# Two transformer layers: state-space mixer, latent attention, MLPs and gated embeddings

A Trainium2 kernel in raw Bass, and a series of changes to it. Each change is traced through the code, then its result is given.

The kernel carries 256 tokens through a state-space layer and an attention layer, each followed by an MLP and a gated embedding step. SP loads weight chunks into the eight slots of `raw`; ACT's `split` copies each into `w_hi`, DVE's `rest` subtracts to form `w_lo`, and PE's `chunk` or `narrow_chunk` multiplies high and low parts into the PSUM pairs `acc["A"]` and `acc["B"]`. ACT copies finished sums out, DVE does scaling and residual adds, and Pool computes the inverse roots. All order between engines comes from counting semaphores: `Walk` keeps each engine's expected counts, and PE's `hold` makes a bank's next write wait for the event that frees it.

## The inputs

The reference program's inputs, by name, type and shape:

~~~text
x: float32 [1, 256, 2048]
p: float32 [2, 1, 256, 256]
positions: int32 [1, 256]
ln_mix: float32 [2, 2048]
ln_mlp: float32 [2, 2048]
mlp_w1: float32 [2, 2048, 8192]
mlp_w2: float32 [2, 8192, 2048]
ple_norm: float32 [2, 2048]
ple_gate_w: float32 [2, 2048, 2048]
ple_proj_w: float32 [2, 256, 2048]
ssm_in_w: float32 [1, 2048, 10304]
ssm_conv_w: float32 [1, 4, 6144]
ssm_conv_b: float32 [1, 6144]
ssm_dt_bias: float32 [1, 64]
ssm_a_log: float32 [1, 64]
ssm_d: float32 [1, 64]
ssm_norm: float32 [1, 4096]
ssm_out_w: float32 [1, 4096, 2048]
kv_in_norm: float32 [2048]
w_dkv: float32 [2048, 512]
ckv_norm: float32 [512]
w_kr: float32 [2048, 64]
w_uk: float32 [512, 2048]
w_uv: float32 [512, 2048]
k_nope_norm: float32 [128]
k_rope_norm: float32 [64]
w_dq: float32 [1, 2048, 512]
cq_norm: float32 [1, 512]
w_uq: float32 [1, 512, 3072]
q_nope_norm: float32 [1, 128]
q_rope_norm: float32 [1, 64]
mla_out_w: float32 [1, 2048, 2048]
~~~

## The kernel

This version passes the check below. Parts that the changes do not touch are left out, as marked.

~~~python
import math
from contextlib import ExitStack, contextmanager
import numpy as np
import concourse.bass as bass
from concourse import mybir
F32, F32R, BF16, I32 = mybir.dt.float32, mybir.dt.float32r, mybir.dt.bfloat16, mybir.dt.int32
ALU, ACT, AX = mybir.AluOpType, mybir.ActivationFunctionType, mybir.AxisListType
P = 128
TOK, NT = 256, 2
D = 2048
KT = D // P
D_FF = 4 * D
PLE = 256
EPS = 1e-6
D_INNER, HEADS, HDIM, GROUPS, STATE, CONV_W = 2 * D, 64, 64, 8, 128, 4
GW = D_INNER // GROUPS
GH = HEADS // GROUPS
GN = GROUPS * STATE
CONV_TILES = (D_INNER + 2 * GN) // P
COL_Z, COL_X, COL_B = 0, D_INNER, 2 * D_INNER
COL_DT = 2 * D_INNER + 2 * GN
MH, NOPE, ROPE, VH, LORA = 16, 128, 64, 128, 512
QH = NOPE + ROPE
HALF = ROPE // 2
QUADS, QUAD = 4, 4
THETA = 10000.0
SCALE = float(QH) ** -0.5
NB = D // 512
RAW, SPL = 8, 4
MASKED = -1e30
TINY = 1e-30
CHUNK = 64
SCRATCH = 8960
Q2 = QUAD * QH - 512
STAT = 80
PI_IN = 3.1415925
HADDS = 2 * (4 * NB + NB) + (GROUPS + 1) * NB
V_MIX, V_MLP, V_PLE, V_KVIN, V_CKV, V_CQ, V_KN, V_QN = 0, 32, 64, 96, 112, 116, 120, 121
V_CONV = 128
V_SSM = 384
V_ROWS = (V_QN + 1, P, (CONV_W + 1) * CONV_TILES - P, D_INNER // P)
DT, DA, NCS, WGT, SKIP = 0, 2, 4, 6, 8
class Walk:
# ... lines 44 to 49 left out
    def tick(self, name):
        k = self.k.get(name, 0)
        self.k[name] = k + 1
        return k
    def now(self, name, less=0):
        return self.at(name, self.k.get(name, 0) - less)
    def skip(self, name, n=1):
        self.k[name] = self.k.get(name, 0) + n
# ... lines 58 to 73 left out
MLP_ROUND = {"G": 64, "act": 4, "ahi": 4, "Tu": 4, "r": 4, "sq": 4, "hadd": 4, "dv": 0, "ac": 0}
SSD_ROUND = {"G": 24, "hadd": 4, "act": 1, "ahi": 1, "gp": 1, "gc": 1, "Tb": 1, "xd": 1, "seg": 2, "ex": 2,
             "Tcb": 1, "off": 1, "mm": 1, "Ty": 1, "yg": 1, "ys": 1, "yr": 1, "yn": 1, "Tyt": 1, "tm": 1,
             "xr": 1, "sz": 1, "Tc": 1, "c0": 1, "cv": 1, "si": 1, "dv": 5, "ac": 0}
QUAD_ROUND = {"G": 8, "ev": 4, "st": 2, "qrs": 2, "qn": 1, "kn": 1, "qrot": 1, "hs": 2, "Tq": 3, "qt": 3, "sc": 4, "mx": 4, "pe": 4,
              "pn": 4, "Tpt": 4, "ptc": 4, "To": 4, "ahi": 4, "act": 4, "dv": 8, "ac": 0}
def trunk_kernel(nc, x, p, positions, ln_mix, ln_mlp, mlp_w1, mlp_w2, ple_norm, ple_gate_w, ple_proj_w,
# ... lines 81 to 84 left out
    with ctx:
        def sb(name, shape, dt=F32):
            return ctx.enter_context(nc.sbuf_tensor(name, shape, dt))
        def sem(name):
            return ctx.enter_context(nc.semaphore(name))
        NH = NT * QUAD
# ... lines 91 to 111 left out
        def part(*shape):
            n, a = math.prod(shape), at[0]
            at[0] += n
            assert at[0] <= SCRATCH, at
            v = scratch[:, a:a + n]
            if len(shape) == 2:
                return v.rearrange("p (a b) -> p a b", a=shape[0])
            if len(shape) == 3:
                return v.rearrange("p (a b c) -> p a b c", a=shape[0], b=shape[1])
            return v
# ... lines 122 to 141 left out
        q8, sq8 = (v.rearrange("p t n -> p (t n)").rearrange("p (n d) -> p n d", d=QH) for v in (qf, sqf))
        ktm, vtm = part(NT, 512), part(NT, 512)
        k_t, q_t = (v[:, :, :].rearrange("p t n -> p (t n)").rearrange("p (a b) -> p a b", a=QUAD)
                    for v in (r_sb, sq_sb))
        qr_t = tmp[:, :, :]
        qrp, kr_t = part(NT * QUAD, P), part(TOK)
        prob = [part(3 * P), part(3 * P)]
        prob_t = part(3 * P)
        kr_tm, krp = part(NT, ROPE), part(NT, P)
        krow_t = sqf[0:ROPE, 0, 0:TOK]
        ksq = part(NT, 512)
        bank = [ctx.enter_context(nc.psum_tensor(f"acc{n}", [P, 512], F32)) for n in range(4)]
        acc = {"A": bank[0:2], "B": bank[2:4]}
        tp = ctx.enter_context(nc.psum_tensor("tp", [P, 4, TOK], F32))
        mid = [ctx.enter_context(nc.psum_tensor(f"mid{n}", [P, 512], F32)) for n in range(2)]
        tflat = tp[:, :, :].rearrange("p a b -> p (a b)")
        ttok = tflat.rearrange("p (t n) -> p t n", t=NT)
        tbank = tflat[:, 0:512]
        dt_t = r_sb[0:HEADS, 0, 0:TOK]
        pairs = lambda v: v[:, :].rearrange("p (a b) -> p a b", a=2)
        first_psum = ((tp[:, 0:2], tp[:, 2:4]), (pairs(mid[0]), pairs(mid[1])),
                      (pairs(bank[2]), pairs(bank[3])), (pairs(bank[0]), pairs(bank[1])))
        first_tmp = (tmp[:, :, :], k_t, q_t, tmp[:, :, :])
        s_raw = [sem(f"loaded{n}") for n in range(RAW)]
        S = {n: sem(n) for n in (
            "hi",
            "lo",
            "used",
# ... lines 170 to 173 left out
            "Tu",
            "Tp",
            "r",
            "sq",
            "hadd",
            "sums",
            "rs",
            "dv", "ac", "po",
            "setup", "vec", "loads", "xin", "pin", "Tv", "vt", "rope_arg", "rope",
            "nt",
            "Tn",
            "dt_x", "dt_e", "dt_u", "dt_ln", "dt_a", "Tcs", "dt_w", "dt_exp",
            "xr",
            "Tc",
            "gc",
            "c0",
            "cv",
            "si",
            "gp",
            "Tb",
# ... lines 194 to 201 left out
            "yg",
            "ys",
            "yr",
            "yn",
            "Tyt",
            "pj",
            "gs",
            "outd",
            "ev",
            "kt",
            "csq",
            "crs",
            "cn",
            "Tkr",
            "krt",
            "hs",
            "st", "qrs",
            "qn", "kn",
            "qrot",
# ... lines 221 to 230 left out
        def c512(start):
            return slice(start, start + 512)
        def row_tiles(weight):
            return weight.rearrange("(r p) n -> p r n", p=P)
        def narrow(v):
            return v.rearrange("p k n -> p (k n)").rearrange("p (k n) -> p k n", n=64)
        @block.sync
        def _(sp):
            w = Walk(sp)
            def load(view, dst=lambda v: v):
                g = w.tick("G")
                if g >= RAW:
                    sp.wait_ge(S["lo"], w.at("G", g - RAW + 1))
                sp.dma_start(dst(raw[:, g % RAW]), view).then_inc(s_raw[g % RAW], 16)
            def unit(weight, cols, r0=0):
                v = row_tiles(weight)
                for k in range(KT // 2):
                    load(v[:, bass.ds(r0 + 2 * k, 2), cols])
# ... lines 249 to 256 left out
            def row128(v):
                return v.rearrange("(a b) -> a b", b=P)
# ... lines 259 to 283 left out
            def mlp(layer):
                up, down = mlp_w1[layer], mlp_w2[layer]
                unit(up, c512(0))
                with w.rounds(3, MLP_ROUND) as q:
                    for j in range(1, 4):
                        unit(up, bass.ds(q * D + 512 * j, 512))
                    for n in range(NB):
                        unit(down, c512(512 * n), q * KT)
                    unit(up, bass.ds(q * D + D, 512))
                for j in range(1, 4):
                    unit(up, c512(3 * D + 512 * j))
                for n in range(NB):
                    unit(down, c512(512 * n), 3 * KT)
            def gates(layer):
                v = row_tiles(ple_proj_w[layer])
                for n in range(NB):
                    load(v[:, :, c512(512 * n)])
                for n in range(NB):
                    unit(ple_gate_w[layer], c512(512 * n))
# ... lines 303 to 308 left out
            def heads(i):
                for col, cols in ((0, 512), (512, Q2)):
                    for k in range(2):
                        load(uq[:, 2 * k:2 * k + 2, bass.ds(i * (QUAD * QH) + col, cols)],
                             lambda v, cols=cols: v[:, :, 0:cols])
                for v in (uk, uv):
                    for k in range(2):
                        load(v[:, 2 * k:2 * k + 2, bass.ds(i * 512, 512)])
# ... lines 317 to 329 left out
        def _(pool):
            w = Walk(pool)
            def own(ins):
                ins.then_inc(S["po"], 1)
                w.tick("po")
                pool.wait_ge(S["po"], w.now("po"))
            values = (-0.5, EPS, 1.0 / D, 1.0 / LORA, 1.0 / NOPE, 1.0 / ROPE)
            for n, v in enumerate(values):
# ... lines 338 to 355 left out
            last.then_inc(S["setup"], 1)
            def root(src, n, dst):
                m = dst.shape[1]
                own(pool.tensor_tensor(dst, src, power[:, values.index(1.0 / n), 0:m], ALU.mult))
                own(pool.tensor_tensor(dst, dst, power[:, 1, 0:m], ALU.add))
                return pool.tensor_tensor(dst, dst, power[:, 0, 0:m], ALU.pow)
            def stream_root(n):
                pool.wait_ge(S["sums"], (n + 1) * NB)
                s = ssq[:, n]
                own(pool.tensor_tensor(s[:, :, 0:2], s[:, :, 0:2], s[:, :, 2:4], ALU.add))
                own(pool.tensor_tensor(rstd[:, n], s[:, :, 0], s[:, :, 1], ALU.add))
                root(rstd[:, n], D, rstd[:, n]).then_inc(S["rs"], 1)
            stream_root(0)
            pool.wait_ge(S["vt"], 1)
            pool.wait_ge(S["dt_exp"], 1)
            pool.wait_ge(S["si"], 4)
            with w.rounds(GROUPS, {"po": 2}) as i:
                pool.wait_ge(S["cv"], i + 4)
                pool.tensor_copy(gcv, taps_t[:, :, bass.ds(i * 4, 4)]).then_inc(S["gc"], 1)
                pool.wait_ge(S["tm"], i + NB)
                pool.tensor_copy(bg, bct[:, :, bass.ds(i, 1), :].rearrange("p a o t -> p (a o) t"))
                pool.tensor_copy(hqg, hq[:, :, bass.ds(i * GH, GH)])
# ... lines 378 to 386 left out
            pool.wait_ge(S["csq"], 3)
            root(small[:, 4:6], ROPE, small[:, 10:12]).then_inc(S["crs"], 1)
            q4 = qf.rearrange("p t (n d) -> p t n d", d=QH)
            qrp4 = qrp.rearrange("p (t n) d -> p t n d", t=NT)
# ... lines 391 to 411 left out
            for n in range(NB):
                pool.wait_ge(S["hadd"], HADDS - NB + 1 + n)
                pool.dma_start(o[:, :, c512(512 * n)], h[:, :, c512(512 * n)]).then_inc(S["outd"], 16)
            pool.wait_ge(S["outd"], 16 * NB)
        @block.scalar
        def _(act):
            w = Walk(act)
            def own(ins):
                ins.then_inc(S["ac"], 1)
                w.tick("ac")
                act.wait_ge(S["ac"], w.now("ac"))
            def split(cols=512):
                g = w.tick("G")
                act.wait_ge(s_raw[g % RAW], w.at("G", g, RAW) * 16 + 16)
                if g >= SPL:
                    act.wait_ge(S["used"], w.at("G", g - SPL + 1))
                act.activation(w_hi[:, g % SPL, :, 0:cols], raw[:, g % RAW, :, 0:cols], ACT.Copy)\
                    .then_inc(S["hi"], 1)
            def unit(jobs=None, halves=8, cols=512):
                before = w.k.get("G", 0)
                for n in range(halves):
                    split(cols)
                    for job in (jobs or {}).get(n, ()):
                        job(before)
            def take(dst, pair, signal, func=ACT.Copy, n=None, late=0, root=None):
                def job(before):
                    act.wait_ge(S["used"], w.at("G", before + late))
                    for t in range(NT):
                        scale = 1.0 if n is None else rstd[:, n, t:t + 1]
                        last = act.activation(dst(t), acc[pair][t][:, 0:dst(t).free_size()], func, scale=scale)
                    w.tick(signal)
                    last.then_inc(S[signal], 1)
                return job
            def act_hi(dst, src=None, event=None):
                def job(before=None):
                    name = event or "tm"
                    act.wait_ge(S[name], w.at(name, w.tick(name) + 1))
                    w.tick("ahi")
                    act.activation(dst, tmp[:, :, :] if src is None else src, ACT.Copy)\
                        .then_inc(S["ahi"], 1)
                return job
            def squares(src, dst, signal):
                if "junk" in w.busy:
                    name, k = w.busy["junk"]
                    act.wait_ge(S[name], w.at(name, k))
                w.busy["junk"] = signal, w.tick(signal) + 1
                for t in range(NT):
                    last = act.activation(junk[:, t, 0:src(t).free_size()], src(t), ACT.Square, accum_out=dst(t))
                last.then_inc(S[signal], 1)
            def sums(n, blk, event="hadd"):
                def job(before=None):
                    if event == "hadd":
                        act.wait_ge(S["hadd"], w.at("hadd", w.tick("hadd") + 1))
                    squares(lambda t: h[:, t, c512(512 * blk)], lambda t: ssq[:, n, t, blk:blk + 1], "sums")
                return job
            def tiles(dst, blk):
                return dst[0][:, 4 * blk:4 * blk + 4]
            for t in range(NT):
                act.dma_start(h[:, t], x[0, t * P:(t + 1) * P, :]).then_inc(S["xin"], 16)
            for n, v in enumerate((ssm_dt_bias[0], ssm_a_log[0], ssm_d[0], q_rope_norm[0], k_rope_norm)):
                act.dma_start(bc[:, n], v.partition_broadcast(P)).then_inc(S["loads"], 16)
            act.dma_start(pos_i[:, :], positions[0].rearrange("(t p) -> p t", p=P),
                          allow_slow_non_contiguous=True).then_inc(S["loads"], 16)
            act.wait_ge(S["xin"], 16 * NT)
            for blk in range(NB):
                act_hi(tiles(xa, blk), first_tmp[blk])()
            split()
            for blk in range(NB):
                sums(0, blk, None)()
            def take_narrow(dst, pair, late=1):
                def job(before):
                    act.wait_ge(S["used"], before + late)
                    act.activation(dst, acc[pair][0][0:HEADS, 0:TOK], ACT.Copy).then_inc(S["nt"], 1)
                return job
            def rope_sines(before):
                act.wait_ge(S["rope_arg"], 1)
                act.activation(sin[:, :, :], ang, ACT.Sin)
                act.activation(cos[:, :, :], turns, ACT.Sin).then_inc(S["rope"], 1)
                act.wait_ge(S["rs"], 1)
            def softplus(before):
                act.wait_ge(S["dt_x"], 1)
                act.activation(pad[1], pad[1], ACT.Exp)
                act.activation(bc[:, 1], bc[:, 1], ACT.Exp).then_inc(S["dt_e"], 1)
                act.wait_ge(S["dt_u"], 1)
                act.activation(pad[3], pad[2], ACT.Ln).then_inc(S["dt_ln"], 1)
            def weights(before):
                act.wait_ge(S["dt_w"], 1)
                act.activation(hq[:, WGT:WGT + 2], pad[0], ACT.Exp).then_inc(S["dt_exp"], 1)
            def rows_out(pair, after_x=False):
                rows = take(lambda t: r_sb[:, t], pair, "xr", n=0)
                def job(before):
                    if after_x:
                        act.wait_ge(S["Tb"], w.at("Tb", w.tick("Tb") + 1))
                    rows(before)
                return job
            def conv_first(taps):
                def job(before=None):
                    act.wait_ge(S["Tc"], w.at("Tc", w.tick("Tc") + 1))
                    if taps is gcv:
                        act.wait_ge(S["gc"], w.at("gc", w.tick("gc") + 1))
                    for j in range(4):
                        last = act.activation(tmp[:, j], tp[:, j], ACT.Identity,
                                              scale=taps[:, CONV_W - 1, j:j + 1],
                                              bias=taps[:, CONV_W, j:j + 1])
                    w.tick("c0")
                    last.then_inc(S["c0"], 1)
                return job
            def conv_silu(dst):
                def job(before=None):
                    act.wait_ge(S["cv"], w.at("cv", w.tick("cv") + 1))
                    w.tick("si")
                    act.activation(dst, tmp[:, :, :], ACT.Silu).then_inc(S["si"], 1)
                return job
            def decays(b):
                def job(before=None):
                    act.wait_ge(S["seg"], w.at("seg", w.tick("seg") + 1))
                    if b == 0:
                        act.wait_ge(S["gp"], w.at("gp", w.tick("gp") + 1))
                    for n in range(GH):
                        last = act.activation(dec[b][:, n], mid[n // 4][:, P * (n % 4):P * (n % 4) + P],
                                              ACT.Exp, bias=hqg[:, NCS + b, n:n + 1])
                    w.tick("ex")
                    last.then_inc(S["ex"], 1)
                return job
            def cb_between(before=None):
                act.wait_ge(S["Tcb"], w.at("Tcb", w.tick("Tcb") + 1))
                w.tick("off")
                act.activation(cbo, tflat[:, P:2 * P], ACT.Copy).then_inc(S["off"], 1)
            def y_sums(before=None):
                act.wait_ge(S["yg"], w.at("yg", w.tick("yg") + 1))
                squares(lambda t: sq_sb[:, t], lambda t: ysum[:, t:t + 1], "ys")
            gate_z = take(lambda t: sz[:, t], "A", "sz", func=ACT.Silu, n=0)
            def conv_jobs(pair, taps, dst):
                return {3: [rows_out(pair)], 5: [conv_first(taps)], 7: [conv_silu(dst)]}
            static = taps_t[:, :, D_INNER // P:]
            unit({2: [take_narrow(dt_t, "A", 0)], 3: [rope_sines], 5: [softplus]})
            for n in range(4):
                if n == 1:
                    weights(None)
                unit(conv_jobs("BA"[n % 2], static[:, :, 4 * n:4 * n + 4],
                               bct[:, n // 2, 4 * (n % 2):4 * (n % 2) + 4]))
            unit(conv_jobs("B", gcv, xs_t))
            unit({3: [gate_z], 5: [decays(0)], 7: [cb_between]})
            unit({0: [decays(1)], 4: [rows_out("B", True)],
                  7: [y_sums, act_hi(tiles(ya, 0)), conv_first(gcv), conv_silu(xs_t)]})
# ... lines 557 to 565 left out
            def mlp(layer, pp, first):
                n = 1 + 3 * layer
                src = tp[:, :, :]
                def middle(pair, j):
                    return {3: [take(lambda t: r_sb[:, t], pair, "r", ACT.Relu, n)],
                            5: [act_hi(tiles(ya, j), src, "Tu")]}
# ... lines 572 to 586 left out
            def gates(layer, pp):
# ... lines 588 to 592 left out
                    def job(before):
                        if layer and j:
                            act.wait_ge(S["hadd"], w.at("hadd", w.tick("hadd") + 1))
                        take_gate(before)
# ... lines 597 to 607 left out
                        jobs[6] = [sums(n + 1, j), act_hi(tiles(ya, j))]
                    unit(jobs)
                if layer == 0:
                    unit({3: [gate(3)], 6: [sums(n + 1, 3), act_hi(tiles(ya, 3))]})
                else:
                    gate(3)(w.k["G"])
            mlp(0, "BA", {1: [sums(1, 1), act_hi(tiles(xa, 1))], 3: [sums(1, 2), act_hi(tiles(xa, 2))],
                          5: [sums(1, 3), act_hi(tiles(xa, 3))]})
            gates(0, "BA")
            def take_c(dst, pair, col):
                def job(before):
                    act.wait_ge(S["rs"], 4)
                    if pair:
                        take(dst, pair, "ev", n=3)(before)
                        act.wait_ge(S["ev"], w.now("ev"))
                    else:
                        act.wait_ge(S["Tn"], 2)
                        for t in range(NT):
                            last = act.activation(dst(t), tbank[:, t * ROPE:(t + 1) * ROPE], ACT.Copy,
                                                  scale=rstd[:, 3, t:t + 1])
                        last.then_inc(S["kt"], 1)
                        act.wait_ge(S["kt"], 1)
                    squares(dst, lambda t: small[:, col + t:col + t + 1], "csq")
                return job
            unit({0: [act_hi(tiles(xa, 0))], 2: [act_hi(tiles(xa, 1))],
                  3: [take_c(lambda t: r_sb[:, t], "B", 0)],
                  4: [act_hi(tiles(xa, 2))], 6: [act_hi(tiles(xa, 3))]})
            start = w.k["G"]
            split()
            act_hi(tiles(ya, 3))()
            split()
            take_c(lambda t: sq_sb[:, t], "A", 2)(start)
            take_narrow(krow_t, "B")(start)
            split()
            split(Q2)
            take_c(lambda t: kr_tm[:, t], None, 4)(start)
            split(Q2)
            act_hi(tiles(xa, 1))()
            def copied(dst, gain):
                act.wait_ge(S["Tq"], w.at("Tq", w.tick("Tq") + 1))
                w.tick("qt")
                act.activation(dst, tp[:, :, :], ACT.Copy, scale=gain).then_inc(S["qt"], 1)
            def exps(j):
                act.wait_ge(S["mx"], w.at("mx", w.tick("mx") + 1))
                b = STAT + 8 * (j % 2)
# ... lines 653 to 658 left out
            def prob_copy():
                act.wait_ge(S["Tpt"], w.at("Tpt", w.tick("Tpt") + 1))
                w.tick("ptc")
                act.activation(prob_t, tflat[:, 0:3 * P], ACT.Copy).then_inc(S["ptc"], 1)
            def take_heads(start):
                jobs = (take(lambda t: qf[:, t, 0:512], "A", "ev", late=2),
                        take(lambda t: qf[:, t, 512:512 + Q2], "B", "ev", late=4),
                        take(lambda t: ktm[:, t], "A", "ev", late=6), take(lambda t: vtm[:, t], "B", "ev", late=8))
                qa, qb, keys, values = [lambda job=job: job(start) for job in jobs]
                def squared(job, dst, src):
                    def both():
                        job()
                        act.wait_ge(S["ev"], w.now("ev"))
                        w.tick("hs")
                        act.activation(dst, src, ACT.Square).then_inc(S["hs"], 1)
                    return both
                return qa, squared(qb, sqf, qf), squared(keys, ksq, ktm), values
# ... lines 676 to 694 left out
            act.wait_ge(S["Tkr"], 1)
            act.activation(kr_t, tflat[:, 0:TOK], ACT.Copy).then_inc(S["krt"], 1)
            split()
            split()
# ... lines 699 to 716 left out
        def _(dve):
            w = Walk(dve)
            def own(ins):
                ins.then_inc(S["dv"], 1)
                w.tick("dv")
                dve.wait_ge(S["dv"], w.now("dv"))
            def on(event, n=None):
                dve.wait_ge(S[event], w.at(event, w.tick(event) + 1))
            def signal(ins, event):
                w.tick(event)
                ins.then_inc(S[event], 1)
            def rest(cols=512):
                g = w.tick("G")
                dve.wait_ge(S["hi"], w.at("G", g + 1))
                dve.tensor_tensor(w_lo[:, g % SPL, :, 0:cols], raw[:, g % RAW, :, 0:cols],
                                  w_hi[:, g % SPL, :, 0:cols].bitcast(F32), ALU.subtract).then_inc(S["lo"], 1)
            def unit(jobs=None, halves=8, cols=512):
                before = w.k.get("G", 0)
                for n in range(halves):
                    rest(cols)
                    for job in (jobs or {}).get(n, ()):
                        job(before)
            def tiles(dst, blk):
                return dst[0][:, 4 * blk:4 * blk + 4], dst[1][:, 4 * blk:4 * blk + 4]
            def lo(dst, src=None):
                def job(before=None):
                    on("ahi")
                    signal(dve.tensor_tensor(dst[1], tmp[:, :, :] if src is None else src,
                                             dst[0].bitcast(F32), ALU.subtract), "act")
                return job
            def gain(col, event="Th"):
                def job(before=None):
                    on(event)
                    g = gng if col is None else vt[:, col:col + 4]
                    signal(dve.tensor_tensor(tmp[:, :, :], tp[:, :, :],
                                             g.unsqueeze(2).to_broadcast([P, 4, TOK]), ALU.mult), "tm")
                return job
            def add(pair, blk, late=0):
                def job(before):
                    dve.wait_ge(S["used"], w.at("G", before + late))
                    for t in range(NT):
                        v = h[:, t, c512(512 * blk)]
                        last = dve.tensor_tensor(v, acc[pair][t][:, :], v, ALU.add)
                    signal(last, "hadd")
# ... lines 761 to 775 left out
            def first_lo(blk):
                lo(tiles(xa, blk), first_tmp[blk])()
# ... lines 778 to 792 left out
                for bits in (5, 14, 23, 34):
                    c = round(rest_of * 2 ** bits) / 2 ** bits
                    rest_of -= c
                    own(dve.scalar_tensor_tensor(ang, turns, -c, ang, ALU.mult, ALU.add))
                own(dve.tensor_scalar(ang, ang, PI_IN, -PI_IN, ALU.min, ALU.max))
                own(dve.scalar_tensor_tensor(turns, ang, -1.0, ang, ALU.mult, ALU.max))
                dve.tensor_scalar(turns, turns, -1.0, math.pi / 2, ALU.mult, ALU.add).then_inc(S["rope_arg"], 1)
            def dt_row(before):
                dve.wait_ge(S["rs"], 1)
                dve.wait_ge(S["Tn"], 1)
                for t in range(NT):
                    last = dve.scalar_tensor_tensor(pad[0][:, t], tbank[:, t * HEADS:(t + 1) * HEADS], rstd[:, 0, t:t + 1],
                                                    bc[:, 0], ALU.mult, ALU.add)
                own(last)
                dve.scalar_tensor_tensor(pad[1], pad[0], -1.0, pad[0], ALU.mult, ALU.min).then_inc(S["dt_x"], 1)
            def dt_log(before):
                dve.wait_ge(S["dt_e"], 1)
                own(dve.tensor_scalar(pad[2], pad[1], 1.0, None, ALU.add))
                dve.tensor_scalar(hq[:, WGT:WGT + 2], pad[2], -1.0, TINY, ALU.add, ALU.add).then_inc(S["dt_u"], 1)
                dve.wait_ge(S["dt_u"], 1)
                own(dve.reciprocal(hq[:, WGT:WGT + 2], hq[:, WGT:WGT + 2]))
# ... lines 814 to 820 left out
            def dt_sums(before):
# ... lines 822 to 826 left out
                dve.tensor_tensor(pad[0][:, 0], tbank[:, 2 * HEADS:3 * HEADS], hq[:, NCS], ALU.add)
                dve.tensor_copy(pad[0][:, 1], cs[:, 1]).then_inc(S["dt_w"], 1)
            def conv_taps(taps, lags):
                def job(before=None):
                    if lags[0] == 1:
                        on("c0")
                    for d in lags:
                        for j in range(4):
                            v = tmp[:, j, d:TOK]
                            last = dve.scalar_tensor_tensor(v, tp[:, j, 0:TOK - d],
                                                            taps[:, CONV_W - 1 - d, j:j + 1], v,
                                                            ALU.mult, ALU.add)
                        if d < lags[-1]:
                            own(last)
                    if lags[-1] == CONV_W - 1:
                        signal(last, "cv")
                    else:
                        own(last)
                return job
            def heads(v, kind):
                return hqg[:, kind].unsqueeze(2).to_broadcast([P, GH, HDIM])
# ... lines 848 to 857 left out
                def job(before=None):
                    on("ex")
                    if b == 0:
                        on("off")
                    v = tflat[:, 2 * P * b:2 * P * b + P].unsqueeze(1).to_broadcast([P, GH, P])
                    last = dve.tensor_tensor(dec[b], v, dec[b], ALU.mult)
                    if b == 1:
                        signal(last, "mm")
# ... lines 866 to 881 left out
            def y_gain(before=None):
                gain(None, "Tyt")()
# ... lines 884 to 907 left out
            def mlp(layer, pp, first):
                def middle(pair, j):
                    def square(before):
                        on("r")
# ... lines 912 to 928 left out
                    def job(before):
                        on("gs")
                        if j == 0:
                            dve.wait_ge(S["pj"], 4 * layer + 4)
                        own(dve.tensor_tensor(r_sb[:, :, :], r_sb[:, :, :], prj[:, :, c512(512 * j)], ALU.mult))
                        v = h[:, :, c512(512 * j)]
                        signal(dve.tensor_tensor(v, v, r_sb[:, :, :], ALU.add), "hadd")
# ... lines 936 to 953 left out
            kv = lambda j: gain(V_KVIN + 4 * j)
            def normalised(v, col, n):
                dve.wait_ge(S["crs"], n)
                for t in range(NT):
                    last = dve.tensor_scalar(v[:, t], v[:, t], small[:, col + t:col + t + 1], None, ALU.mult)
                return last
            def normal_cq(before):
                normalised(r_sb, 6, 1).then_inc(S["cn"], 1)
            jobs = {n: [kv(n // 2) if n % 2 == 0 else lo(tiles(xa, n // 2))] for n in range(8)}
            jobs[7].append(normal_cq)
# ... lines 964 to 988 left out
            pad_a, pad_b = (v.rearrange("p (a b) -> p a b", a=NT) for v in (pad_a, pad_b))
            rotate(two(krp), two(kr_tm), cos[:, :, :], sin[:, :, :], pad_a, pad_b).then_inc(S["cn"], 1)
            qn = q8[:, :, 0:NOPE]
            k8 = ktm.rearrange("p t n -> p (t n)").rearrange("p (n d) -> p n d", d=NOPE)
# ... lines 993 to 1057 left out
        def _(pe):
            w = Walk(pe)
            def hold(banks, event):
                for b in banks:
                    if b in w.busy:
                        name, k = w.busy[b]
                        pe.wait_ge(S[name], w.at(name, k))
                k = w.tick(event) + 1
                for b in banks:
                    w.busy[b] = event, k
            def on(event):
                pe.wait_ge(S[event], w.at(event + "'", w.tick(event + "'") + 1))
            def chunk(x, tile, pair, first, last, cols=512, view=None, k_n=2, signal=True):
                g = w.tick("G")
                pe.wait_ge(S["lo"], w.at("G", g + 1))
                hi, lo_ = w_hi[:, g % SPL], w_lo[:, g % SPL]
                if view:
                    hi, lo_ = view(hi), view(lo_)
                for k in range(k_n):
                    for t in range(NT):
                        rows = slice(t * P, t * P + P)
                        dst = acc[pair][t][:, 0:cols]
                        xh, xl = x[0][:, tile + k, rows], x[1][:, tile + k, rows]
                        wh, wl = hi[:, k, 0:cols], lo_[:, k, 0:cols]
                        pe.matmul(dst, xh, wh, start=first and k == 0, stop=False)
                        pe.matmul(dst, xh, wl, start=False, stop=False)
                        mm = pe.matmul(dst, xl, wh, start=False, stop=last and k == k_n - 1)
                mm.then_inc(S["used"], 1)
            def narrow_chunk(x, pair, need=0):
                hold(pair, "nt")
                g = w.tick("G")
                pe.wait_ge(S["lo"], g + 1)
                hi, lo_ = narrow(w_hi[:, g % SPL]), narrow(w_lo[:, g % SPL])
                dst = acc[pair][0][0:HEADS, 0:TOK]
                for k in range(KT):
                    if need and k % 4 == 0:
                        pe.wait_ge(S["act"], need + k // 4)
                    pe.matmul(dst, hi[:, k], x[0][:, k], start=k == 0, stop=False)
                    pe.matmul(dst, lo_[:, k], x[0][:, k], start=False, stop=False)
                    mm = pe.matmul(dst, hi[:, k], x[1][:, k], start=False, stop=k == KT - 1)
                mm.then_inc(S["used"], 1)
            def turn_narrow(src, event):
                on("nt")
                hold("T", event)
                for t in range(NT):
                    last = pe.transpose(tbank[:, t * HEADS:(t + 1) * HEADS], src[:, t * P:t * P + P],
                                        ident[0:HEADS, 0:HEADS])
                last.then_inc(S["Tn"], 1)
            def unit(x, pair, event, jobs=None, need=None):
                hold(pair, event)
                for n in range(8):
                    if need and n % 2 == 0:
                        pe.wait_ge(S["act"], w.at("act", need[n // 2]))
                    chunk(x, 2 * n, pair, n == 0, n == 7)
                    for job in (jobs or {}).get(n, ()):
                        job()
            def flip(src, per, n, m):
                for j in range(n):
                    for t in range(m):
                        last = pe.transpose(per(j, t), src(j, t), ident[:, :])
                return last
            def feature(j, t):
                return tp[:, j, t * P:t * P + P]
            def turn_h(blk, updates):
                def job():
                    if updates:
                        pe.wait_ge(S["hadd"], updates)
                    hold("T", "act")
                    flip(lambda j, t: h[:, t, 512 * blk + P * j:512 * blk + P * j + P], feature, 4, NT)\
                        .then_inc(S["Th"], 1)
                return job
# ... lines 1129 to 1134 left out
            pe.wait_ge(S["xin"], 16 * NT)
            for blk in range(NB):
                if blk == 0:
                    hold("T", "act")
                else:
                    w.skip("act")
                src = lambda j, t: h[:, t, 512 * blk + P * j:512 * blk + P * j + P]
                dst = lambda j, t: first_psum[blk][j // 2][:, j % 2, t * P:t * P + P]
                flip(src, dst, 4, NT).then_inc(S["Th"], 1)
            narrow_chunk(xa, "A", 1)
            def cumulative():
                pe.wait_ge(S["dt_a"], 1)
                hold("T", "dt_w")
                for t in range(NT):
                    pe.matmul(tbank[:, t * HEADS:(t + 1) * HEADS], upper[:, :], hq[:, DA + t], start=True, stop=True)
                pe.matmul(tbank[:, NT * HEADS:(NT + 1) * HEADS], upper[:, P - 1:P].to_broadcast([P, P]),
                          hq[:, DA], start=True, stop=True).then_inc(S["Tcs"], 1)
            def turn_rows():
                on("xr")
                hold("T", "cv")
                flip(lambda j, t: r_sb[:, t, P * j:P * j + P], feature, 4, NT).then_inc(S["Tc"], 1)
            def turn_back():
                on("si")
# ... lines 1158 to 1161 left out
                def job():
                    if b == 0:
                        on("gp")
                    hold("M", "ex")
                    for m in range(2):
                        pe.matmul(mid[m][:, :], identb[:, :], maskb[:, :].unsqueeze(1).to_broadcast([P, 4, P]),
                                  start=True, stop=False)
                        for n in range(4):
                            a = hqg[:, DA + b, 4 * m + n:4 * m + n + 1].to_broadcast([P, P])
                            last = pe.matmul(mid[m][:, n * P:n * P + P], a, upper[:, :], start=False, stop=n == 3)
                    last.then_inc(S["seg"], 1)
# ... lines 1173 to 1190 left out
            def out_piece(jobs, pairs):
                pe.wait_ge(S["act"], w.now("act"))
                for n in range(NB):
                    hold(pairs[n % 2], "hadd")
                    for k in range(2):
                        chunk(ya, 2 * k, pairs[n % 2], k == 0, k == 1)
                        for job in jobs.get(2 * n + k, ()):
                            job()
            pe.wait_ge(S["setup"], 2)
            unit(xa, "B", "xr", {1: [lambda: turn_narrow(dt_t, "dt_x")]})
            for n in range(3):
                unit(xa, "AB"[n % 2], "xr", {0: [cumulative], 1: [turn_rows]} if n == 0 else {1: [turn_rows]})
            unit(xa, "B", "xr", {1: [turn_rows]})
            w.skip("si'", 4)
            unit(xa, "A", "sz", {1: [turn_rows]})
            unit(xa, "B", "xr", {0: [turn_back], 1: [exponents(0)], 3: [c_b], 4: [exponents(1)], 7: [y_products]})
            unit(xa, "A", "sz", {4: [turn_y], 6: [turn_rows]})
            with w.rounds(GROUPS - 2, SSD_ROUND):
                out_piece({1: [turn_back], 2: [exponents(0)], 4: [c_b], 5: [exponents(1)]}, "BA")
# ... lines 1210 to 1214 left out
            def needs(posted):
                return [w.k["act"] - posted + 1 + n for n in range(4)]
# ... lines 1217 to 1254 left out
            unit(ya, "B", "ev", {2: [turn_h(3, base + 8)], 4: [turn_h(0, 0)], 6: [turn_h(1, 0)]}, needs(3))
            def turn_c(n):
                def job():
                    src = (r_sb, sq_sb)[n]
                    pe.wait_ge(S["cn"], n + 1)
                    hold("T", "act")
                    flip(lambda j, t: src[:, t, P * j:P * j + P], feature, 4, NT).then_inc(S["Th"], 1)
                return job
            unit(xa, "A", "ev", {0: [turn_h(2, 0)], 2: [turn_h(3, 0)], 6: [turn_c(0)]}, needs(2))
            narrow_chunk(xa, "B")
            pe.wait_ge(S["act"], w.k["act"])
            def heads(jobs=None):
                for n, (x, pair, tile, cols) in enumerate(((ya, "A", 12, 512), (ya, "B", 12, Q2),
                                                           (xa, "A", 4, 512), (xa, "B", 4, 512))):
                    for k in range(2):
                        if k == 0:
                            hold(pair, "ev")
                        chunk(x, tile + 2 * k, pair, k == 0, k == 1, cols)
                        yield
            def fill(chunks, n=1):
                for _ in range(n):
                    next(chunks)
            chunks = heads()
            fill(chunks)
            turn_narrow(krow_t, "kt")
            fill(chunks)
            turn_c(1)()
            c_kv = w.k["act"]
            fill(chunks, 2)
            pe.wait_ge(S["act"], c_kv)
            fill(chunks)
            pe.wait_ge(S["cn"], 3)
            hold("T", "krt")
            flip(lambda j, t: krp[:, t], lambda j, t: tflat[:, t * P:t * P + P], 1, NT).then_inc(S["Tkr"], 1)
            fill(chunks, 3)
            pe.wait_ge(S["krt"], 1)
            def attend(chunks, plan):
                plan, taken_out = iter(plan), w.k["ev"]
                def beside():
                    fill(chunks, next(plan))
# ... lines 1295 to 1297 left out
                for src, event in ((q4[:, :, :, 0:NOPE], "qn"), (r4, "qrot"), (k4, "kn")):
                    on(event)
                    hold("TU", "qt")
                    flip(lambda j, t: src[:, t, j], feature, QUAD, NT).then_inc(S["Tq"], 1)
                    beside()
                def scores(j):
                    if j >= 2:
                        pe.wait_ge(S["pe"], w.now("pe", 1 - j))
                    if j == 0:
                        pe.wait_ge(S["qt"], w.now("qt"))
                    m = mid[j % 2]
                    pe.matmul(m[:, 0:3 * P], identb[:, :], amask[:, :], start=True, stop=False)
# ... lines 1310 to 1320 left out
                def weigh(j):
                    if j == 0:
                        pe.wait_ge(S["ev"], w.at("ev", taken_out))
                    pe.wait_ge(S["ptc"], w.now("ptc"))
                    hold("U", "act")
                    v = [vtm[:, t, j * VH:(j + 1) * VH] for t in range(NT)]
# ... lines 1327 to 1359 left out
_INS = ["x", "p", "positions", "ln_mix", "ln_mlp", "mlp_w1", "mlp_w2", "ple_norm", "ple_gate_w", "ple_proj_w",
# ... lines 1361 to 1363 left out
def kernel(**inputs):
# ... lines 1365 to 1368 left out
    for name in _INS:
        a = np.ascontiguousarray(inputs[name])
        arrays[f"in_{name}"] = a
        args.append(nc.dram_tensor(f"in_{name}", a.shape, mybir.dt.from_np(a.dtype), kind="ExternalInput").ap())
    out = nc.dram_tensor("out_0", (1, TOK, D), F32, kind="ExternalOutput").ap()
# ... lines 1374 to 1377 left out
~~~

## The check

Each version is built for the chip and then run in the instruction-level simulator with its race detector on. The run must end, and the outputs must be finite and agree with the reference within bounds. A version can fail by a data race (a PSUM bank conflict among them), a semaphore race, a deadlock, NaN or inf, wrong values, a read of memory that it has not written, or a refusal by the build. The simulator fills memory that was never written with NaN and refuses most reads of bytes that still belong to an earlier tile.

## Change 1, to the kernel above

~~~diff
--- before.py
+++ after.py
@@ -148,7 +148,6 @@
         prob = [part(3 * P), part(3 * P)]
         prob_t = part(3 * P)
         kr_tm, krp = part(NT, ROPE), part(NT, P)
-        krow_t = sqf[0:ROPE, 0, 0:TOK]
         ksq = part(NT, 512)
         bank = [ctx.enter_context(nc.psum_tensor(f"acc{n}", [P, 512], F32)) for n in range(4)]
         acc = {"A": bank[0:2], "B": bank[2:4]}
@@ -157,7 +156,6 @@
         tflat = tp[:, :, :].rearrange("p a b -> p (a b)")
         ttok = tflat.rearrange("p (t n) -> p t n", t=NT)
         tbank = tflat[:, 0:512]
-        dt_t = r_sb[0:HEADS, 0, 0:TOK]
         pairs = lambda v: v[:, :].rearrange("p (a b) -> p a b", a=2)
         first_psum = ((tp[:, 0:2], tp[:, 2:4]), (pairs(mid[0]), pairs(mid[1])),
                       (pairs(bank[2]), pairs(bank[3])), (pairs(bank[0]), pairs(bank[1])))
@@ -180,8 +178,6 @@
             "rs",
             "dv", "ac", "po",
             "setup", "vec", "loads", "xin", "pin", "Tv", "vt", "rope_arg", "rope",
-            "nt",
-            "Tn",
             "dt_x", "dt_e", "dt_u", "dt_ln", "dt_a", "Tcs", "dt_w", "dt_exp",
             "xr",
             "Tc",
@@ -208,7 +204,6 @@
             "gs",
             "outd",
             "ev",
-            "kt",
             "csq",
             "crs",
             "cn",
@@ -475,14 +470,9 @@
             act.wait_ge(S["xin"], 16 * NT)
             for blk in range(NB):
                 act_hi(tiles(xa, blk), first_tmp[blk])()
-            split()
             for blk in range(NB):
                 sums(0, blk, None)()
-            def take_narrow(dst, pair, late=1):
-                def job(before):
-                    act.wait_ge(S["used"], before + late)
-                    act.activation(dst, acc[pair][0][0:HEADS, 0:TOK], ACT.Copy).then_inc(S["nt"], 1)
-                return job
+            split()
             def rope_sines(before):
                 act.wait_ge(S["rope_arg"], 1)
                 act.activation(sin[:, :, :], ang, ACT.Sin)
@@ -544,7 +534,7 @@
             def conv_jobs(pair, taps, dst):
                 return {3: [rows_out(pair)], 5: [conv_first(taps)], 7: [conv_silu(dst)]}
             static = taps_t[:, :, D_INNER // P:]
-            unit({2: [take_narrow(dt_t, "A", 0)], 3: [rope_sines], 5: [softplus]})
+            unit({3: [rope_sines], 5: [softplus]})
             for n in range(4):
                 if n == 1:
                     weights(None)
@@ -614,19 +604,11 @@
             mlp(0, "BA", {1: [sums(1, 1), act_hi(tiles(xa, 1))], 3: [sums(1, 2), act_hi(tiles(xa, 2))],
                           5: [sums(1, 3), act_hi(tiles(xa, 3))]})
             gates(0, "BA")
-            def take_c(dst, pair, col):
+            def take_c(dst, pair, col, late=0):
                 def job(before):
                     act.wait_ge(S["rs"], 4)
-                    if pair:
-                        take(dst, pair, "ev", n=3)(before)
-                        act.wait_ge(S["ev"], w.now("ev"))
-                    else:
-                        act.wait_ge(S["Tn"], 2)
-                        for t in range(NT):
-                            last = act.activation(dst(t), tbank[:, t * ROPE:(t + 1) * ROPE], ACT.Copy,
-                                                  scale=rstd[:, 3, t:t + 1])
-                        last.then_inc(S["kt"], 1)
-                        act.wait_ge(S["kt"], 1)
+                    take(dst, pair, "ev", n=3, late=late)(before)
+                    act.wait_ge(S["ev"], w.now("ev"))
                     squares(dst, lambda t: small[:, col + t:col + t + 1], "csq")
                 return job
             unit({0: [act_hi(tiles(xa, 0))], 2: [act_hi(tiles(xa, 1))],
@@ -637,10 +619,9 @@
             act_hi(tiles(ya, 3))()
             split()
             take_c(lambda t: sq_sb[:, t], "A", 2)(start)
-            take_narrow(krow_t, "B")(start)
             split()
             split(Q2)
-            take_c(lambda t: kr_tm[:, t], None, 4)(start)
+            take_c(lambda t: kr_tm[:, t], "B", 4, late=1)(start)
             split(Q2)
             act_hi(tiles(xa, 1))()
             def copied(dst, gain):
@@ -799,9 +780,9 @@
                 dve.tensor_scalar(turns, turns, -1.0, math.pi / 2, ALU.mult, ALU.add).then_inc(S["rope_arg"], 1)
             def dt_row(before):
                 dve.wait_ge(S["rs"], 1)
-                dve.wait_ge(S["Tn"], 1)
+                dve.wait_ge(S["used"], 1)
                 for t in range(NT):
-                    last = dve.scalar_tensor_tensor(pad[0][:, t], tbank[:, t * HEADS:(t + 1) * HEADS], rstd[:, 0, t:t + 1],
+                    last = dve.scalar_tensor_tensor(pad[0][:, t], acc["A"][t][:, 0:HEADS], rstd[:, 0, t:t + 1],
                                                     bc[:, 0], ALU.mult, ALU.add)
                 own(last)
                 dve.scalar_tensor_tensor(pad[1], pad[0], -1.0, pad[0], ALU.mult, ALU.min).then_inc(S["dt_x"], 1)
@@ -1141,7 +1122,9 @@
                 src = lambda j, t: h[:, t, 512 * blk + P * j:512 * blk + P * j + P]
                 dst = lambda j, t: first_psum[blk][j // 2][:, j % 2, t * P:t * P + P]
                 flip(src, dst, 4, NT).then_inc(S["Th"], 1)
-            narrow_chunk(xa, "A", 1)
+            pe.wait_ge(S["act"], NB)
+            hold("A", "dt_x")
+            chunk(xa, 0, "A", True, True, HEADS, narrow, KT)
             def cumulative():
                 pe.wait_ge(S["dt_a"], 1)
                 hold("T", "dt_w")
@@ -1197,7 +1180,7 @@
                         for job in jobs.get(2 * n + k, ()):
                             job()
             pe.wait_ge(S["setup"], 2)
-            unit(xa, "B", "xr", {1: [lambda: turn_narrow(dt_t, "dt_x")]})
+            unit(xa, "B", "xr")
             for n in range(3):
                 unit(xa, "AB"[n % 2], "xr", {0: [cumulative], 1: [turn_rows]} if n == 0 else {1: [turn_rows]})
             unit(xa, "B", "xr", {1: [turn_rows]})
@@ -1261,7 +1244,8 @@
                     flip(lambda j, t: src[:, t, P * j:P * j + P], feature, 4, NT).then_inc(S["Th"], 1)
                 return job
             unit(xa, "A", "ev", {0: [turn_h(2, 0)], 2: [turn_h(3, 0)], 6: [turn_c(0)]}, needs(2))
-            narrow_chunk(xa, "B")
+            hold("B", "ev")
+            chunk(xa, 0, "B", True, True, ROPE, narrow, KT)
             pe.wait_ge(S["act"], w.k["act"])
             def heads(jobs=None):
                 for n, (x, pair, tile, cols) in enumerate(((ya, "A", 12, 512), (ya, "B", 12, Q2),
@@ -1276,11 +1260,9 @@
                     next(chunks)
             chunks = heads()
             fill(chunks)
-            turn_narrow(krow_t, "kt")
-            fill(chunks)
             turn_c(1)()
             c_kv = w.k["act"]
-            fill(chunks, 2)
+            fill(chunks, 3)
             pe.wait_ge(S["act"], c_kv)
             fill(chunks)
             pe.wait_ge(S["cn"], 3)
~~~

The change computes the dt and rope-key columns token-major through `chunk` instead of `narrow_chunk` and `turn_narrow`, dropping `nt`, `Tn` and `kt`, and moves one ACT `split()` behind the first four `sums`. Two things are to be checked: whether each later write to `acc["A"]` and `acc["B"]` waits until `dt_row` and `take_c` have read them, and whether the reordered chunks and splits leave no circular wait.

The first `chunk` overwrites banks used by `first_psum[3]` after `pe.wait_ge(S["act"], NB)`, all four blocks. `dt_row` reads `acc["A"]` after `used` 1 and waits in `own(last)` before it posts `dt_x`. `hold("A", "dt_x")` records that event, so the next unit on "A" waits for it. For the rope key PE expects `ev` 1, 2, 3 on B, A, B, and ACT posts them from `take_c` on `r_sb`, `sq_sb` and `kr_tm`. The rope chunk waits for 1, the first head on "A" for 2 and the first on "B" for 3, so each read precedes its overwrite.

The moved `split()` follows four `sums(0, blk, None)`, which wait only on ACT's own `sums`. Call the count at `start` s. `split` number s+4 and `take_c` with `late=1` need `used` s+1, the rope chunk alone, which needs `ev` 1 and split s. Head chunk one needs `ev` 2, posted once `used` is s; head chunk three, the first on "B", needs `ev` 3, posted after split s+3 once `used` is s+1. Splits s to s+4 all precede `act_hi(tiles(xa, 1))`, and `fill` takes 1+3+1+3 = 8 chunks. No wait points back.

Verdict: it passes the check.

Result: the version passed the check.

## Change 2, on top of change 1

~~~diff
--- before.py
+++ after.py
@@ -148,6 +148,7 @@
         prob = [part(3 * P), part(3 * P)]
         prob_t = part(3 * P)
         kr_tm, krp = part(NT, ROPE), part(NT, P)
+        krow_t = sqf[0:ROPE, 0, 0:TOK]
         ksq = part(NT, 512)
         bank = [ctx.enter_context(nc.psum_tensor(f"acc{n}", [P, 512], F32)) for n in range(4)]
         acc = {"A": bank[0:2], "B": bank[2:4]}
@@ -156,6 +157,7 @@
         tflat = tp[:, :, :].rearrange("p a b -> p (a b)")
         ttok = tflat.rearrange("p (t n) -> p t n", t=NT)
         tbank = tflat[:, 0:512]
+        dt_t = r_sb[0:HEADS, 0, 0:TOK]
         pairs = lambda v: v[:, :].rearrange("p (a b) -> p a b", a=2)
         first_psum = ((tp[:, 0:2], tp[:, 2:4]), (pairs(mid[0]), pairs(mid[1])),
                       (pairs(bank[2]), pairs(bank[3])), (pairs(bank[0]), pairs(bank[1])))
@@ -178,6 +180,8 @@
             "rs",
             "dv", "ac", "po",
             "setup", "vec", "loads", "xin", "pin", "Tv", "vt", "rope_arg", "rope",
+            "nt",
+            "Tn",
             "dt_x", "dt_e", "dt_u", "dt_ln", "dt_a", "Tcs", "dt_w", "dt_exp",
             "xr",
             "Tc",
@@ -204,6 +208,7 @@
             "gs",
             "outd",
             "ev",
+            "kt",
             "csq",
             "crs",
             "cn",
@@ -470,9 +475,14 @@
             act.wait_ge(S["xin"], 16 * NT)
             for blk in range(NB):
                 act_hi(tiles(xa, blk), first_tmp[blk])()
+            split()
             for blk in range(NB):
                 sums(0, blk, None)()
-            split()
+            def take_narrow(dst, pair, late=1):
+                def job(before):
+                    act.wait_ge(S["used"], before + late)
+                    act.activation(dst, acc[pair][0][0:HEADS, 0:TOK], ACT.Copy).then_inc(S["nt"], 1)
+                return job
             def rope_sines(before):
                 act.wait_ge(S["rope_arg"], 1)
                 act.activation(sin[:, :, :], ang, ACT.Sin)
@@ -534,7 +544,7 @@
             def conv_jobs(pair, taps, dst):
                 return {3: [rows_out(pair)], 5: [conv_first(taps)], 7: [conv_silu(dst)]}
             static = taps_t[:, :, D_INNER // P:]
-            unit({3: [rope_sines], 5: [softplus]})
+            unit({2: [take_narrow(dt_t, "A", 0)], 3: [rope_sines], 5: [softplus]})
             for n in range(4):
                 if n == 1:
                     weights(None)
@@ -780,9 +790,9 @@
                 dve.tensor_scalar(turns, turns, -1.0, math.pi / 2, ALU.mult, ALU.add).then_inc(S["rope_arg"], 1)
             def dt_row(before):
                 dve.wait_ge(S["rs"], 1)
-                dve.wait_ge(S["used"], 1)
+                dve.wait_ge(S["Tn"], 1)
                 for t in range(NT):
-                    last = dve.scalar_tensor_tensor(pad[0][:, t], acc["A"][t][:, 0:HEADS], rstd[:, 0, t:t + 1],
+                    last = dve.scalar_tensor_tensor(pad[0][:, t], tbank[:, t * HEADS:(t + 1) * HEADS], rstd[:, 0, t:t + 1],
                                                     bc[:, 0], ALU.mult, ALU.add)
                 own(last)
                 dve.scalar_tensor_tensor(pad[1], pad[0], -1.0, pad[0], ALU.mult, ALU.min).then_inc(S["dt_x"], 1)
@@ -1122,9 +1132,7 @@
                 src = lambda j, t: h[:, t, 512 * blk + P * j:512 * blk + P * j + P]
                 dst = lambda j, t: first_psum[blk][j // 2][:, j % 2, t * P:t * P + P]
                 flip(src, dst, 4, NT).then_inc(S["Th"], 1)
-            pe.wait_ge(S["act"], NB)
-            hold("A", "dt_x")
-            chunk(xa, 0, "A", True, True, HEADS, narrow, KT)
+            narrow_chunk(xa, "A", 1)
             def cumulative():
                 pe.wait_ge(S["dt_a"], 1)
                 hold("T", "dt_w")
@@ -1180,7 +1188,7 @@
                         for job in jobs.get(2 * n + k, ()):
                             job()
             pe.wait_ge(S["setup"], 2)
-            unit(xa, "B", "xr")
+            unit(xa, "B", "xr", {1: [lambda: turn_narrow(dt_t, "dt_x")]})
             for n in range(3):
                 unit(xa, "AB"[n % 2], "xr", {0: [cumulative], 1: [turn_rows]} if n == 0 else {1: [turn_rows]})
             unit(xa, "B", "xr", {1: [turn_rows]})
~~~

The change returns the dt columns to `narrow_chunk`, `take_narrow` and `turn_narrow`, restores the earlier `split()` position, and leaves the rope key on `chunk`. Two things are to be checked: whether the counts of `nt`, `Tn` and `dt_x` agree between posters and waiters with only the dt user left, and whether `narrow_chunk` overwrites `acc["A"][0]` only after the first transposes there have been read.

`take_narrow` posts `nt` once; `on("nt")` in `turn_narrow` and the next `hold` of "A" both wait for 1. `turn_narrow` posts `Tn` once, and `dt_row` waits for 1. `dt_row` posts `dt_x` once, for `softplus` and for `cumulative`, whose `hold("T", "dt_w")` finds `dt_x` 1. `take_c` uses `ev` and asks for neither `nt` nor `Tn`. PE stops for `nt` after the second chunk of the "B" unit; ACT reaches `take_narrow` after split 3, below `SPL`, and needs only `used` 1 from `narrow_chunk`. The counts agree and nothing circles.

`first_psum[3]` put half of the fourth block in `bank[0]`, which is `acc["A"][0]`. `hold` finds "A" free, and `act` 1 does not cover the fourth block. `narrow_chunk` also waits for `lo` 1, which `rest` posts after `hi` 1. On ACT, a strict FIFO, that `split()` stands behind four `act_hi` calls, the last of which waits for `tm` 4 to read `first_tmp[3]`, the copy taken from those banks. `bank[0]` has been read by then.

Verdict: it passes the check.

Result: the version passed the check.

## Change 3, to the kernel above

~~~diff
--- before.py
+++ after.py
@@ -619,7 +619,6 @@
                     act.wait_ge(S["rs"], 4)
                     if pair:
                         take(dst, pair, "ev", n=3)(before)
-                        act.wait_ge(S["ev"], w.now("ev"))
                     else:
                         act.wait_ge(S["Tn"], 2)
                         for t in range(NT):
~~~

The change removes ACT's wait on `ev` between the copies that `take` issues in `take_c` and the `squares` that follow. Two things are to be checked: whether `squares` reads `r_sb` and `sq_sb` only after the activations writing them have completed, and whether the counts on `ev` that other engines wait for still match its increments.

`take` issues one activation per `t`, writing `dst(t)`, here `r_sb[:, 0]` and `r_sb[:, 1]`, and the second posts `ev`. `squares` then issues `ACT.Square` activations on the same engine that read `src(t)`, the same rows. Between them the only remaining wait is the one for `junk`, on `S["sums"]`. That count was posted by an earlier `squares` whose activations precede both copies, so it says nothing about them. Both sides sit in ACT's queue, but order of issue is not completion: the Trainium skill's VectorE page reports same-engine reads after writes going stale without a semaphore, a ScalarE result among them. The first `Square` reads `r_sb` with no order behind the copy that wrote it, which is a data race. `sq_sb` has the same gap later; the `kr_tm` branch keeps its `kt` wait.

On `ev`, `take` still ticks and posts once per call. PE's `narrow_chunk(xa, "B")` still waits for 1 and the first head on "A" for 2, so the counts match; the fault is solely the unordered read.

Verdict: it fails with a data race.

Result: the version failed with a data race.

~~~text
RaceCondition: Single-core race (core 0)
READ(r_sb) without proper synchronization with prior op WRITE(r_sb) which is Activation instruction #921, but this READ is only synchronized with Activation instructions through #918.
Prior Instruction I-3863 : ACT Activation wait:S[used]>=525 out=[dt.float32@r_sb_set:[[1024, 128], [1, 512]]] in=[dt.float32@acc2_set:[[512, 128], [1, 512]], 0, dt.float32@rstd_set+6:[[12, 128], [1, 1]], 0] func=ActivationFunctionType.Copy 
Current Instruction I-3866 : ACT Activation wait:S[sums]>=16 out=[dt.bfloat16@junk_set:[[1024, 128], [1, 512]], dt.float32@small_set:[[96, 128], [1, 1]]] in=[dt.float32@r_sb_set:[[1024, 128], [1, 512]], 0, 1, 0] func=ActivationFunctionType.Square 
~~~
